# A change to a kernel

A Trainium2 kernel in raw Bass. Each change is traced through the code before it is run; then its result is given, and at the end why.

## The inputs

From the reference program:

~~~python
D_MODEL = 1024
BATCH = 1
SEQ = 256
DEPTH = 1
CHUNK = 64
D_MIX = D_MODEL
ATTN_HEADS = 8
ATTN_KV_HEADS = 2
HEAD_DIM = 64
ATTN_GROUP = ATTN_HEADS // ATTN_KV_HEADS
WINDOW = 128
WIN_CHUNKS = WINDOW // CHUNK
BAND = (WIN_CHUNKS + 1) * CHUNK
D_ATTN = ATTN_HEADS * HEAD_DIM
D_KV = ATTN_KV_HEADS * HEAD_DIM
POOL_WINDOWS = (2, 4, 8, 16)
POOL_GROUPS = len(POOL_WINDOWS)
D_POOL = D_MIX - D_ATTN
POOL_GROUP_DIM = D_POOL // POOL_GROUPS
D_IN = D_ATTN + 2 * D_KV + D_POOL
REL_BUCKETS = 32
REL_MAX_DIST = 128
PEER_KEYS = 128
PEER_EXPERTS = PEER_KEYS * PEER_KEYS
PEER_HEADS = 8
PEER_TOPK = 16
PEER_QDIM = 256
PEER_HALF = PEER_QDIM // 2
PEER_TOKEN_BLOCK = 128
EPS = 1e-6
NEG_INF = -1e30
N_HEADS = 8
HEAD_DIM_2 = D_MODEL // N_HEADS
ATTN_WIDTH = N_HEADS * HEAD_DIM_2
ROT_DIM = HEAD_DIM_2 // 4
ROPE_THETA = 500000.0
MOBA_BLOCK = 256
MOBA_TOPK = 3
Q_CHUNK = 32
LRU_WIDTH = D_MODEL
LRU_BLOCKS = 4
LRU_BLOCK_WIDTH = LRU_WIDTH // LRU_BLOCKS
CONV_WIDTH = 4
LRU_C = 8.0
def setup_inputs(seed=0):
    out = dict(first_inputs(seed))
    for name, value in second_inputs(seed + 1).items():
        if name != "x":
            out[name + "_2"] = value
    return out
def setup_inputs(seed=0):
    import zlib
    import numpy as np
    out = dict(_drawn_inputs(seed))
    spreads = {}
    factors = {'norm1_g': 3.441,
     'q_norm_g': 8.0,
     'k_norm_g': 8.0,
     'attn_sinks': 8.0,
     'pool_scale': 11.863,
     'norm2_g': 56.696,
     'b_rg_a_2': 64.0,
     'b_rg_i_2': 64.0,
     'rel_bias': 3.382,
     'attn_pre_norm_2': 6.232,
     'attn_post_norm_2': 32.027,
     'conv_b_2': 43.223,
     'mlp_pre_norm_2': 28.8,
     'mlp_post_norm_2': 33.855}
    for name, (base, spread) in spreads.items():
        noise = np.random.default_rng([zlib.crc32(name.encode()), seed]).standard_normal(out[name].shape)
        drawn = base * np.exp(spread * noise) if base else spread * noise
        out[name] = jnp.asarray(drawn.astype(out[name].dtype))
    for name, factor in factors.items():
        out[name] = (out[name] * factor).astype(out[name].dtype)
    return out
~~~

## The kernel

This version passes the check below. Parts that the changes do not touch are left out, as marked.

~~~python
import math
from contextlib import ExitStack
import numpy as np
import concourse.bass as bass
from concourse import mybir
F32 = mybir.dt.float32
F32R = mybir.dt.float32r
U32 = mybir.dt.uint32
ALU = mybir.AluOpType
ACT = mybir.ActivationFunctionType
AX = mybir.AxisListType.X
P = 128
SEQ = 256
NT = SEQ // P
D = 1024
NC_ = D // P
EPS = 1e-6
NEG = -1e30
FLT_LOW = -3.0e38
HEADS = 8
KV = 2
HD = 64
QK_COLS = (HEADS + KV) * HD
CHUNK = 64
REL_LO = -(P + P - 1)
REL_N = 384
POOL_WINDOWS = (2, 4, 8, 16)
PAD = 16
PH = 8
TOPK = 16
NKEYS = 128
SLOTS = NT * TOPK
TOPK_STAGES = 17
ROT = 32
HD2 = 128
RING = 4
SPLIT = 4
AHEAD = 3
SPLIT_FIRST = 27
GRING = 8
W_Q, W_KV, W_P, W_OUT, W_PQ = 0, 4, 6, 10, 18
W_QK2, W_XG2, W_V2, W_GATES = 34, 50, 66, 74
W_BA, W_BL, W_OUT2, W_MLP, W_END = 90, 98, 106, 114, 178
F_P, F_PQ, F_QK2, F_XG2, F_RG, F_GATES = 0, 4, 20, 36, 52, 68
F_BA, F_BL, F_UP = 84, 92, 100
C_N1, C_PS, C_AP, C_CW, C_CB, C_BA, C_BI, C_LAM, C_MP, C_END = 0, 8, 12, 20, 52, 60, 68, 76, 84, 92
def bc(ap, axis, n):
    a = ap.unsqueeze(axis)
    shape = list(a.shape)
    shape[axis] = n
    return a.broadcast_to(shape)
def build(nc, A, out):
    ctx = ExitStack()
    with ctx:
        def sb(name, shape, dt=F32):
            return ctx.enter_context(nc.sbuf_tensor(name, shape, dt))
        def sem(name):
            return ctx.enter_context(nc.semaphore(name))
        ps = ctx.enter_context(nc.psum_tensor("ps", [P, 8, 512], F32))
        def banks(b, n=1):
            return ps[:, b:b + n, :].rearrange("p b n -> p (b n)")
        ring = sb("ring", [P, RING, 1024])
        x = sb("x", [P, NT, D])
        xn = sb("xn", [P, NT, D])
        w_hl = sb("w_hl", [P, SPLIT, 2, 1024], F32R)
        xT = sb("xT", [P, 2, NC_, SEQ], F32R)
        with nc.sbuf_tensor("arena", [P, 16384], F32) as arena:
# ... lines 68 to 71 left out
        bias = sb("bias", [P, HEADS, SEQ])
        causal = sb("causal", [P, SEQ])
        prob = sb("prob", [P, 3072])
        row_gain = sb("row_gain", [P, D])
        ident = sb("ident", [P, P])
# ... lines 77 to 81 left out
        rel_sb = sb("rel_sb", [32, HEADS])
        iota16 = sb("iota16", [P, TOPK])
        ssq = sb("ssq", [P, NT])
        msq = sb("msq", [P, NT])
        root = sb("root", [P, NT])
        rinv = sb("rinv", [P, NT])
        qk_ss = sb("qk_ss", [P, 2 * 10])
# ... lines 89 to 99 left out
        def view(buf, at, *dims):
            n = math.prod(dims)
            names = " ".join(f"d{i}" for i in range(len(dims)))
            return buf[:, at:at + n].rearrange(
                f"p ({names}) -> p {names}", **{f"d{i}": v for i, v in enumerate(dims)})
# ... lines 105 to 133 left out
        def prob_group(b, g):
            if b == 0:
                return arena[:, 2560 + 512 * g:3072 + 512 * g]
            if g < 4:
                return arena[:, 2048 + 512 * g:2560 + 512 * g]
            return bias[:, 2 * g - 8:2 * g - 6, :].rearrange("p a b -> p (a b)")
# ... lines 140 to 163 left out
        rel_dram = nc.dram_tensor("rel_scratch", (HEADS, P, REL_N), F32).ap()
# ... lines 165 to 167 left out
        w_ready = [sem(f"w_ready{i}") for i in range(RING)]
        w_used, w_hi, w_lo, rgw_ld = map(sem, ("w_used", "w_hi", "w_lo", "rgw_ld"))
        const_ready = sem("const_ready")
        sq_done, ms_done, root_done, inv_done = map(sem, ("sq_done", "ms_done", "root_done", "inv_done"))
        xn_done, tr_done, xT_act, xT_dve = map(sem, ("xn_done", "tr_done", "xT_act", "xT_dve"))
        rel_mm, rel_cp = sem("rel_mm"), sem("rel_cp")
        qksq_done, v1_done, qkms, qkroot, qkinv_s, qk_scaled, qn_done = map(
            sem, ("qksq_done", "v1_done", "qkms", "qkroot", "qkinv_s", "qk_scaled", "qn_done"))
        rg_done, proj_evac, gated_evac = map(sem, ("rg_done", "proj_evac", "gated_evac"))
# ... lines 177 to 180 left out
            sem, ("s_done", "s_evac", "mx_step", "negm_done", "exp_done", "den_step", "p_done"))
        pT_done, pT_evac, pv_done, o_evac, oT_done, aT_done, aT_lo = map(
            sem, ("pT_done", "pT_evac", "pv_done", "o_evac", "oT_done", "aT_done", "aT_lo"))
        mlp_done, mix_added = sem("mlp_done"), sem("mix_added")
        spx, spa = sem("spx"), sem("spa")
        sc_done, sc_evac = sem("sc_done"), sem("sc_evac")
        tk = sem("tk")
# ... lines 188 to 197 left out
        post_step, hid_done = map(sem, ("post_step", "hid_done"))
        def hold(eng, s, value):
            eng.wait_ge(s, value)
            eng.sem_inc(passed[eng.engine], 1)
# ... lines 202 to 204 left out
        def _(sp_):
            for t in range(NT):
                sp_.dma_start(x[:, t, :], A["x"][:, t, :]).then_inc(x_ld[t], 16)
            for n in range(RING):
                sp_.dma_start(ring[:, n, :], A["weights"][n]).then_inc(w_ready[n], 16)
            groups = (W_END - RING) // RING
            with sp_.Fori(0, groups) as j:
                for s in range(RING):
                    sp_.wait_ge(w_lo, j * RING + (s + 1))
                    sp_.dma_start(ring[:, s, :], A["weights"][RING * (j + 1) + s]).then_inc(w_ready[s], 16)
            for n in range(RING * (groups + 1), W_END):
                sp_.wait_ge(w_lo, n - RING + 1)
                sp_.dma_start(ring[:, n % RING, :], A["weights"][n]).then_inc(w_ready[n % RING], 16)
        @block.gpsimd
        def _(pool):
            pool.memset(ident[:], 0.0).then_inc(const_ready, 1)
            pool.memset(zeros[:], 0.0).then_inc(const_ready, 1)
            pool.memset(causal[:], 0.0).then_inc(const_ready, 1)
            pool.iota(iota16[:], [[1, TOPK]], base=0, channel_multiplier=0,
                      allow_small_or_imprecise_dtypes=True).then_inc(const_ready, 1)
            pool.memset(pp[:, :, 0:PAD], 0.0).then_inc(const_ready, 1)
            pool.wait_ge(const_ready, 5)
            pool.affine_select(out=ident[:], in_=ident[:], compare_op=ALU.not_equal, fill=1.0, base=0,
                               pattern=[[-1, P]], channel_multiplier=1).then_inc(const_ready, 1)
            pool.affine_select(out=causal[:], in_=causal[:], compare_op=ALU.is_ge, fill=NEG, base=P,
                               pattern=[[-1, SEQ]], channel_multiplier=1).then_inc(const_ready, 1)
            def split_lo(n, i=None):
                if i is None:
                    pool.wait_ge(w_hi, n + 1)
                else:
                    hold(pool, w_hi, i * 8 + (n + 1))
                pool.tensor_tensor(w_hl[:, n % SPLIT, 1, :], ring[:, n % RING, :],
                                   w_hl[:, n % SPLIT, 0, :].bitcast(F32), ALU.subtract).then_inc(w_lo, 1)
            with pool.Fori(0, SPLIT_FIRST // 8) as i:
                for n in range(8):
                    split_lo(n, i)
            for n in range(SPLIT_FIRST // 8 * 8, SPLIT_FIRST):
                split_lo(n)
            def gather(h, c):
                n = h * SLOTS + c
                if n >= GRING:
                    pool.wait_ge(v_used, n - GRING + 1)
                pool.indirect_dma_start(uv_ring[:, n % GRING, :], None, A["peer_uv"],
                                        bass.IndirectOffsetOnAxis(idx_all[:, h, c:c + 1], 0))\
                    .then_inc(uv_ready[n % GRING], 16)
            for h in range(PH):
                pool.wait_ge(tk, (h + 1) * TOPK_STAGES)
                for c in range(SLOTS):
                    gather(h, c)
                    n = SPLIT_FIRST + c - 1
                    if h == 0 and SPLIT_FIRST <= n < W_QK2:
                        split_lo(n)
            with pool.Fori(0, (W_END - W_QK2) // 8) as i:
                for n in range(W_QK2, W_QK2 + 8):
                    split_lo(n, i)
        @block.scalar
        def _(act):
# ... lines 262 to 269 left out
            act.dma_start(subk[:], A["subkeys"]).then_inc(srow_ld, 16)
            def square_sum(t, src):
                act.activation(xn[:, t, :], src, ACT.Square, accum_out=ssq[:, t:t + 1]).then_inc(sq_done, 1)
            def square_root(r):
                act.wait_ge(ms_done, r + 1)
                act.activation(root[:], msq[:], ACT.Sqrt).then_inc(root_done, 1)
            def split_hi(n, i=None, step=8):
                def at(value, scale):
                    return value if i is None else i * scale + value
                act.wait_ge(w_ready[n % RING], at(16 * (n // RING + 1), step // RING * 16))
                if n >= SPLIT:
                    act.wait_ge(w_used, at(n - SPLIT + 1, step))
                act.activation(w_hl[:, n % SPLIT, 0, :], ring[:, n % RING, :], ACT.Identity).then_inc(w_hi, 1)
            def evac_xT(k, gain):
                for c in range(NC_):
                    if c % 2 == 0:
                        act.wait_ge(tr_done, 4 * k + c // 2 + 1)
                    i = act.activation(xT[:, 0, c, :], banks(0, 4)[:, c * SEQ:(c + 1) * SEQ], ACT.Identity,
                                       scale=1.0 if gain is None else cols[:, gain + c:gain + c + 1])
                    if c % 2:
                        i.then_inc(xT_act, 1)
            def evac_proj(f, dst, func=ACT.Identity, bias=0.0):
                return act.activation(dst, banks(f % 2)[:, 0:SEQ], func, bias=bias)
            def loop_evac(f0, n0, i, m, dst, func=ACT.Identity):
                split_hi(n0 + m + AHEAD, i)
                act.wait_ge(w_used, i * 8 + (n0 + m + 1))
                act.activation(dst, banks((f0 + m) % 2)[:, 0:SEQ], func).then_inc(proj_evac, 1)
            act.wait_ge(x_ld[0], 16)
            square_sum(0, x[:, 0, :])
            square_root(0)
            for n in range(3):
                split_hi(n)
            act.wait_ge(cols_ld, 16)
            act.wait_ge(spx, 2)
            act.activation(sp[:, 1, :], sp[:, 0, :], ACT.Exp).then_inc(spa, 1)
            evac_xT(0, C_N1)
            act.wait_ge(rel_mm, 1)
            act.copy(rel_tab[0:HEADS, :], banks(7)[0:HEADS, 0:REL_N]).then_inc(rel_cp, 1)
            act.wait_ge(rel_cp, 1)
# ... lines 309 to 332 left out
            def prob_view(t):
                k = P * (t + 1)
                return prob[:, 1024 * t:1024 * t + HEADS * k].rearrange("p (h k) -> p h k", h=HEADS)
# ... lines 336 to 346 left out
            def evac_probT(b):
                for g in range(6):
                    act.wait_ge(pT_done, 6 * b + g + 1)
                    act.copy(prob_group(b, g), banks(4 * b + g % 2)).then_inc(pT_evac, 1)
# ... lines 351 to 358 left out
            for t in range(NT):
                act.wait_ge(oT_done, t + 1)
                act.activation(yT[:, 0, 0:4, t * P:(t + 1) * P],
                               banks(t).rearrange("p (c n) -> p c n", c=4), ACT.Identity).then_inc(aT_done, 1)
            for n in range(W_OUT + AHEAD + 5, W_PQ + AHEAD):
                split_hi(n)
            for t in range(NT):
                act.wait_ge(mix_added, t + 1)
                act.activation(xn[:, t, :], x[:, t, :], ACT.Square, accum_out=ssq[:, t:t + 1]).then_inc(sq_done, 1)
            square_root(1)
            evac_xT(1, None)
            def queries(i):
                def query(m):
                    split_hi(W_PQ + 8 * i + m + AHEAD)
                    act.wait_ge(w_used, i * 8 + (W_PQ + m + 1))
                    act.activation(qpT[:, m // 2 % 2, m % 2, :], banks((F_PQ + m) % 2)[:, 0:SEQ],
                                   ACT.Identity).then_inc(proj_evac, 1)
                def scores_out(hh):
                    act.wait_ge(sc_done, i * 4 + (hh + 1))
                    act.activation(sc_all[:, i * 4 + hh, :],
                                   banks(6 + hh % 2), ACT.Identity).then_inc(sc_evac, 1)
                for m in range(8):
                    query(m)
                    if m % 2 == 0 and m:
                        scores_out(m // 2 - 1)
                scores_out(3)
            def gate_exps(h):
                act.wait_ge(tk, h * TOPK_STAGES + 10)
                if h >= 2:
                    act.wait_ge(gates_done, h - 1)
                for t in range(NT):
                    act.activation(ex[:, h % 2, t, :], best[:, t, :], ACT.Exp, bias=nbest[:, t:t + 1],
                                   accum_out=exs[:, h % 2, t:t + 1]).then_inc(ex_done, 1)
            def x2_square(t):
                act.wait_ge(x2_done, t + 1)
                act.activation(xn[:, t, :], x[:, t, :], ACT.Square, accum_out=ssq[:, t:t + 1]).then_inc(sq_done, 1)
            def pair_weights(h, p):
                n = h * SLOTS + 2 * p
                act.wait_ge(dots_done, n + 2)
                act.activation(gel[:, n:n + 2], acts[:, n:n + 2], ACT.Gelu).then_inc(gel_done, 1)
                act.wait_ge(w_done, n // 2 + 1)
                for m in (n, n + 1):
                    if m >= GRING:
                        act.wait_ge(v_used, m - GRING + 1)
                    act.activation(diag[:, m % GRING, :], ident[:], ACT.Identity,
                                   scale=wts[:, m:m + 1]).then_inc(diag_made, 1)
# ... lines 405 to 411 left out
                        gate_exps(h + 1)
                    if h == PH - 1 and p == 12:
                        x2_square(0)
            x2_square(1)
            square_root(2)
            act.dma_start(rg_w, A["rg_weights"]).then_inc(rgw_ld, 16)
            act.dma_start(rope_cos, A["rope_cos"]).then_inc(cst_ld, 16)
            act.dma_start(rope_sin, A["rope_sin"]).then_inc(cst_ld, 16)
            act.dma_start(row_gain[:], A["attn_post"].broadcast_to([P, D])).then_inc(row_ld, 16)
            evac_xT(2, C_AP)
            with act.Fori(0, 2) as i:
                for m in range(8):
                    loop_evac(F_QK2, W_QK2, i, m, projT[:, bass.ds(i * 8 + m, 1), :].rearrange("p a b -> p (a b)"))
# ... lines 425 to 450 left out
            def gate_evacs(first):
                for m in range(first, first + 8):
                    split_hi(W_GATES + m + AHEAD)
                    act.wait_ge(w_used, W_GATES + m + 1)
                    evac_proj(F_GATES + m, projT[:, 32 + m, :], ACT.Sigmoid).then_inc(proj_evac, 1)
# ... lines 456 to 464 left out
            gate_evacs(8)
            for n in range(W_BA + AHEAD, W_MLP + AHEAD):
                split_hi(n)
            act.wait_ge(w_used, W_OUT2 + 8)
            square_sum(0, banks(4, 2))
            square_sum(1, banks(6, 2))
            square_root(3)
            for t in range(NT):
                act.wait_ge(post_step, 2 * t + 2)
                act.activation(xn[:, t, :], x[:, t, :], ACT.Square, accum_out=ssq[:, t:t + 1]).then_inc(sq_done, 1)
            act.dma_start(row_gain[:], A["mlp_post"].broadcast_to([P, D])).then_inc(row_ld, 16)
            square_root(4)
            evac_xT(3, C_MP)
            def mlp_turn(i):
                for m in range(16):
                    if not isinstance(i, int):
                        split_hi(W_MLP + m + AHEAD, i, 16)
                    elif W_MLP + 16 * i + m + AHEAD < W_END:
                        split_hi(W_MLP + 16 * i + m + AHEAD)
                    if m < 8:
                        act.wait_ge(w_used, i * 16 + (W_MLP + m + 1))
                        act.activation(hid[:, m, :], banks((F_UP + m) % 2)[:, 0:SEQ], ACT.Relu).then_inc(proj_evac, 1)
            with act.Fori(0, 3) as i:
                mlp_turn(i)
            mlp_turn(3)
            act.wait_ge(mlp_done, 1)
            square_sum(0, banks(4, 2))
            square_sum(1, banks(6, 2))
            square_root(5)
            for t in range(NT):
                act.wait_ge(post_step, 4 + 2 * t + 2)
                act.dma_start(out[t], x[:, t, :]).then_inc(out_st, 16)
            act.wait_ge(out_st, 16 * NT)
        @block.vector
        def _(dve):
            def rstd(r):
                dve.wait_ge(sq_done, 2 * (r + 1))
                dve.tensor_scalar(msq[:], ssq[:], 1.0 / D, EPS, ALU.mult, ALU.add).then_inc(ms_done, 1)
                dve.wait_ge(root_done, r + 1)
                dve.reciprocal(rinv[:], root[:]).then_inc(inv_done, 1)
                dve.wait_ge(inv_done, r + 1)
            def normalised(with_gain=False):
                for t in range(NT):
                    if with_gain:
                        dve.scalar_tensor_tensor(out=xn[:, t, :], in0=x[:, t, :], scalar=rinv[:, t:t + 1],
                                                 in1=row_gain[:], op0=ALU.mult, op1=ALU.mult).then_inc(xn_done, 1)
                    else:
                        dve.tensor_scalar(xn[:, t, :], x[:, t, :], rinv[:, t:t + 1], None,
                                          ALU.mult).then_inc(xn_done, 1)
            def split_lo(pair, c, src):
                return dve.tensor_tensor(pair[:, 1, c, :], src, pair[:, 0, c, :].bitcast(F32), ALU.subtract)
            def evac_xT(k, gain):
                for c in range(NC_):
                    if c % 2 == 0:
                        dve.wait_ge(xT_act, 4 * k + c // 2 + 1)
                    src = banks(0, 4)[:, c * SEQ:(c + 1) * SEQ]
                    i = dve.scalar_tensor_tensor(out=xT[:, 1, c, :], in0=src,
                                                 scalar=1.0 if gain is None else cols[:, gain + c:gain + c + 1],
                                                 in1=xT[:, 0, c, :].bitcast(F32), op0=ALU.mult, op1=ALU.subtract)
                    if c % 2:
                        i.then_inc(xT_dve, 1)
            dve.wait_ge(x_ld[1], 16)
            dve.tensor_tensor_reduce(xn[:, 1, :], x[:, 1, :], x[:, 1, :], 1.0, 0.0, ALU.mult, ALU.add,
                                     ssq[:, 1:2]).then_inc(sq_done, 1)
            rstd(0)
            normalised()
            dve.wait_ge(cols_ld, 16)
            lam = cols[:, C_LAM:C_LAM + 8]
            count = [0]
            def chain(i):
                count[0] += 1
                i.then_inc(spx, 1)
                dve.wait_ge(spx, count[0])
            chain(dve.tensor_scalar(sp[:, 2, :], lam, -1.0, None, ALU.mult))
            dve.tensor_tensor(sp[:, 0, :], lam, sp[:, 2, :], ALU.min).then_inc(spx, 1)
            count[0] += 1
            evac_xT(0, C_N1)
            dve.wait_ge(spa, 1)
            chain(dve.tensor_scalar(sp[:, 3, :], sp[:, 1, :], 2.0, None, ALU.add))
            chain(dve.reciprocal(sp[:, 4, :], sp[:, 3, :]))
# ... lines 545 to 599 left out
            def prob_view(t):
                k = P * (t + 1)
                return prob[:, 1024 * t:1024 * t + HEADS * k].rearrange("p (h k) -> p h k", h=HEADS)
# ... lines 603 to 642 left out
            for t in range(NT):
                dve.wait_ge(aT_done, t + 1)
                dve.tensor_tensor(yT[:, 1, 0:4, t * P:(t + 1) * P], banks(t).rearrange("p (c n) -> p c n", c=4),
                                  yT[:, 0, 0:4, t * P:(t + 1) * P].bitcast(F32), ALU.subtract).then_inc(aT_lo, 1)
            dve.wait_ge(w_used, W_OUT + 8)
            for t in range(NT):
                dve.tensor_tensor(x[:, t, :], x[:, t, :], banks(4 + 2 * t, 2), ALU.add).then_inc(mix_added, 1)
            rstd(1)
            dve.wait_ge(row_ld, 16)
            normalised(with_gain=True)
            evac_xT(1, None)
            LANES = [(r, r // 2, r % 2) for r in range(4)]
            def topk_stage(h, stage):
                if stage == 0:
# ... lines 657 to 715 left out
            def topk(h):
                for stage in range(TOPK_STAGES):
                    topk_stage(h, stage)
            def make_gates(h):
                dve.wait_ge(ex_done, (h + 1) * NT)
                dve.reciprocal(exr[:, h % 2, :], exs[:, h % 2, :]).then_inc(gt_step, 1)
                dve.wait_ge(gt_step, h + 1)
                dve.tensor_tensor(gates[:, h % 2, :].rearrange("p (t k) -> p t k", t=NT), ex[:, h % 2],
                                  bc(exr[:, h % 2, :], 2, TOPK), ALU.mult).then_inc(gates_done, 1)
            def expert_dots(h, p):
                for c in (2 * p, 2 * p + 1):
                    n = h * SLOTS + c
                    u = uv_ring[:, n % GRING, 0:D]
                    dve.wait_ge(uv_ready[n % GRING], 16 * (n // GRING + 1))
                    dve.tensor_tensor_reduce(u, u, xn[:, c // TOPK, :], 1.0, 0.0, ALU.mult, ALU.add,
                                             acts[:, n:n + 1]).then_inc(dots_done, 1)
                    if h < PH - 1 and c < TOPK_STAGES:
                        topk_stage(h + 1, c)
            def pair_weights(h, p):
                n = h * SLOTS + 2 * p
                dve.wait_ge(gates_done, h + 1)
                dve.wait_ge(gel_done, n // 2 + 1)
                dve.tensor_tensor(wts[:, n:n + 2], gates[:, h % 2, 2 * p:2 * p + 2], gel[:, n:n + 2],
                                  ALU.mult).then_inc(w_done, 1)
            def add_experts(t):
                dve.wait_ge(v_used, PH * SLOTS - (NT - 1 - t) * TOPK)
                dve.tensor_tensor(x[:, t, :], x[:, t, :], banks(2 + 2 * t, 2), ALU.add).then_inc(x2_done, 1)
# ... lines 743 to 750 left out
                if h < PH - 1:
                    make_gates(h + 1)
            add_experts(1)
            rstd(2)
            normalised()
            evac_xT(2, C_AP)
            dve.wait_ge(cst_ld, 80)
            for n in range(2):
                rows = projT[0:ROT, 8 * n:8 * n + 8, :]
# ... lines 760 to 821 left out
                dve.wait_ge(merged_done, 3 * m + 2)
                split_lo(yT, m, projT[:, 32 + m, :]).then_inc(merged_done, 1)
            def post_norm(r, n):
                rstd(r)
                for t in range(NT):
                    dve.scalar_tensor_tensor(out=xn[:, t, :], in0=banks(4 + 2 * t, 2), scalar=rinv[:, t:t + 1],
                                             in1=row_gain[:], op0=ALU.mult, op1=ALU.mult).then_inc(post_step, 1)
                    dve.wait_ge(post_step, 4 * n + 2 * t + 1)
                    dve.tensor_tensor(x[:, t, :], x[:, t, :], xn[:, t, :], ALU.add).then_inc(post_step, 1)
            dve.wait_ge(row_ld, 32)
            post_norm(3, 0)
            rstd(4)
            normalised()
            evac_xT(3, C_MP)
            with dve.Fori(0, 4) as i:
                for m in range(8):
                    dve.wait_ge(proj_evac, i * 8 + (F_BA + m + 1))
                    dve.tensor_tensor(hid[:, m, :], hid[:, m, :], hid[:, m, :], ALU.mult).then_inc(hid_sq, 1)
                    dve.wait_ge(hid_sq, i * 16 + (2 * m + 1))
# ... lines 841 to 844 left out
            post_norm(5, 1)
        @block.tensor
        def _(pe):
            def transposes(k):
                for t in range(NT):
                    pe.wait_ge(xn_done, 2 * k + t + 1)
                    for c in range(NC_):
                        i = pe.transpose(banks(0, 4)[:, c * SEQ + t * P:c * SEQ + (t + 1) * P],
                                         xn[:, t, c * P:(c + 1) * P], ident[:])
                        if t == NT - 1 and c % 2 == 1:
                            i.then_inc(tr_done, 1)
            def weight(n, turn=None):
                pe.wait_ge(w_lo, n + 1 if turn is None else turn * 8 + (n + 1))
                return w_hl[:, n % SPLIT]
            def matmul3(dst, lhs, rhs, start, stop):
                pe.matmul(dst, lhs[0], rhs[0], start=start, stop=False)
                pe.matmul(dst, lhs[0], rhs[1], start=False, stop=False)
                return pe.matmul(dst, lhs[1], rhs[0], start=False, stop=stop)
            def parts(pair, *where):
                return [pair[(slice(None), k) + where] for k in range(2)]
            def product(f, n, rhs, wait, turn=None):
                w = weight(n, turn)
                wait()
                for c in range(NC_):
                    i = matmul3(banks(f % 2)[:, 0:SEQ], parts(w, slice(c * P, (c + 1) * P)), rhs(c),
                                c == 0, c == NC_ - 1)
                i.then_inc(w_used, 1)
            xTc = lambda c: parts(xT, c, slice(None))
            def fresh_xTc(k):
                def chunk(c):
                    if c % 2 == 0:
                        pe.wait_ge(xT_dve, 4 * k + c // 2 + 1)
                    return xTc(c)
                return chunk
            yTc = lambda c: parts(yT, c, slice(None))
            evacuated = lambda f, turn=None: (lambda: pe.wait_ge(
                proj_evac, f - 1 if turn is None else turn * 8 + (f - 1)))
            def row_product(n, lhs, first, last):
                w = weight(n)
                for t in range(NT):
                    for half in range(2):
                        i = matmul3(banks(4 + 2 * t + half), lhs(t), parts(w, slice(half * 512, (half + 1) * 512)),
                                    first, last)
                i.then_inc(w_used, 1)
            pe.wait_ge(const_ready, 7)
            pe.wait_ge(cst_ld, 48)
            pe.matmul(banks(7)[0:HEADS, 0:REL_N], rel_sb[:], onehot[:], start=True, stop=True).then_inc(rel_mm, 1)
            transposes(0)
            pe.wait_ge(rel_cp, 1)
            for n in range(4):
                w = weight(W_Q + n)
                for cc in range(2):
                    c = 2 * n + cc
                    if cc == 0:
                        pe.wait_ge(xT_dve, n + 1)
                    for t in range(NT):
                        i = matmul3(banks(4 + t), parts(xT, c, slice(t * P, (t + 1) * P)),
                                    parts(w, slice(cc * 512, (cc + 1) * 512)), c == 0, c == 7)
# ... lines 903 to 938 left out
            def prob_view(t):
                k = P * (t + 1)
                return prob[:, 1024 * t:1024 * t + HEADS * k].rearrange("p (h k) -> p h k", h=HEADS)
            GROUPS = [(0, 0, 0), (0, 0, 1), (1, 0, 0), (1, 0, 1), (1, 1, 0), (1, 1, 1)]
# ... lines 943 to 970 left out
            pe.wait_ge(aT_lo, 2)
            for c in range(4):
                row_product(W_OUT + 4 + c, lambda t: parts(yT, c, slice(t * P, (t + 1) * P)), False, c == 3)
            transposes(1)
            with pe.Fori(0, 2) as i:
                def key_scores(m):
                    hh, p = m // 2, m % 2
                    pe.wait_ge(proj_evac, i * 8 + (F_PQ + m + 1))
                    if hh >= 2 and p == 0:
                        pe.wait_ge(sc_evac, i * 4 + (hh - 1))
                    for t in range(NT):
                        j = pe.matmul(banks(6 + hh % 2)[:, (2 * t + p) * P:(2 * t + p + 1) * P],
                                      qpT[:, hh % 2, p, t * P:(t + 1) * P],
                                      subk[:, bass.ds(i * 8 + m, 1), :].rearrange("p a b -> p (a b)"),
                                      start=True, stop=True)
                    if p == 1:
                        j.then_inc(sc_done, 1)
# ... lines 988 to 992 left out
            def open_sums(b):
                for n in range(4):
                    j = pe.matmul(banks(b + n), zeros[:, 0:P], zeros[:], start=True, stop=False)
                return j
            def close_sums(b, count=4):
                for n in range(count):
                    j = pe.matmul(banks(b + n), zeros[:, 0:P], zeros[:], start=False, stop=True)
                return j
# ... lines 1001 to 1006 left out
                                      uv_ring[:, n % GRING, D + half * 512:D + (half + 1) * 512],
                                      start=(h == 0 and c % TOPK == 0), stop=(h == PH - 1 and c % TOPK == TOPK - 1))
                    j.then_inc(v_used, 1)
            transposes(2)
            with pe.Fori(0, 2) as i:
                for m in range(8):
                    product(F_QK2 + m, W_QK2 + m, fresh_xTc(2) if m == 0 else xTc, evacuated(F_QK2 + m, i), i)
            def swapped_rows(n):
                pe.wait_ge(proj_evac, F_QK2 + 8 * n + 8)
                if n:
                    pe.wait_ge(rope_step, 1)
                for hp in range(4):
                    i = pe.matmul(banks(4 + hp)[0:ROT], swap[:],
                                  projT[0:ROT, 8 * n + 2 * hp:8 * n + 2 * hp + 2, :].rearrange("p a b -> p (a b)"),
                                  start=True, stop=True)
                i.then_inc(swp_done, 1)
# ... lines 1023 to 1074 left out
            for c in range(NC_):
                pe.wait_ge(merged_done, 3 * c + 3)
                row_product(W_OUT2 + c, lambda t: parts(yT, c, slice(t * P, (t + 1) * P)), c == 0, c == 7)
            transposes(3)
            pe.wait_ge(gated_evac, 16)
            open_sums(4)
            with pe.Fori(0, 4) as i:
                for m in range(8):
                    product(F_UP + m, W_MLP + m, fresh_xTc(3) if m == 0 else xTc, lambda: pe.wait_ge(proj_evac, i * 8 + (F_UP + m - 17)), 2 * i)
                for m in range(8):
                    w = weight(W_MLP + 8 + m, 2 * i)
                    pe.wait_ge(hid_done, i * 8 + (m + 1))
                    for t in range(NT):
                        for half in range(2):
                            j = matmul3(banks(4 + 2 * t + half), parts(yT, m, slice(t * P, (t + 1) * P)),
                                        parts(w, slice(half * 512, (half + 1) * 512)), False, False)
                    j.then_inc(w_used, 1)
            close_sums(4).then_inc(mlp_done, 1)
def t5_buckets():
    rel = REL_LO + np.arange(REL_N)
    n = np.abs(rel)
    large = 8 + (np.log(np.maximum(n, 1).astype(np.float32) / np.float32(8)) / np.float32(math.log(16))
                 * np.float32(8)).astype(np.int32)
    return np.where(rel > 0, 16, 0) + np.where(n < 8, n, np.minimum(large, 15))
def feature_tiles(w):
    k, n = w.shape
    return w.reshape(k // P, P, n // P, P).transpose(2, 1, 0, 3).reshape(n // P, P, k)
def kernel(**inputs):
# ... lines 1103 to 1127 left out
    def column(name):
        return g[name][0].reshape(-1, P).T
# ... lines 1130 to 1163 left out
    for name, a in arrays.items():
        a = np.ascontiguousarray(a)
        feed[f"in_{name}"] = a
        aps[name] = nc.dram_tensor(f"in_{name}", a.shape, mybir.dt.from_np(a.dtype), kind="ExternalInput").ap()
    out = nc.dram_tensor("out_x", (NT, P, D), F32, kind="ExternalOutput").ap()
# ... lines 1169 to 1172 left out
~~~

## The check

Each version is built for the chip and then run in the instruction-level simulator with its race detector on. The run must end, and the outputs must be finite and agree with the reference within bounds. A version can fail by a data race, a semaphore race, a deadlock, NaN or inf, wrong values, a read of memory that it has not written, or a refusal by the build. The simulator fills memory that was never written with NaN and refuses most reads of bytes that still belong to an earlier tile.

## Change 1, to the kernel above

~~~diff
--- before.py
+++ after.py
@@ -82,7 +82,8 @@
         rel_sb = sb("rel_sb", [32, HEADS])
         iota16 = sb("iota16", [P, TOPK])
         ssq = sb("ssq", [P, NT])
-        msq = sb("msq", [P, NT])
+        root_spare = sb("root_spare", [P, 1])
+        eps_col = sb("eps_col", [P, 1])
         root = sb("root", [P, NT])
         rinv = sb("rinv", [P, NT])
         qk_ss = sb("qk_ss", [P, 2 * 10])
@@ -168,7 +169,8 @@
         w_ready = [sem(f"w_ready{i}") for i in range(RING)]
         w_used, w_hi, w_lo, rgw_ld = map(sem, ("w_used", "w_hi", "w_lo", "rgw_ld"))
         const_ready = sem("const_ready")
-        sq_done, ms_done, root_done, inv_done = map(sem, ("sq_done", "ms_done", "root_done", "inv_done"))
+        spare_set = sem("spare_set")
+        sq_done, root_done, inv_done = map(sem, ("sq_done", "root_done", "inv_done"))
         xn_done, tr_done, xT_act, xT_dve = map(sem, ("xn_done", "tr_done", "xT_act", "xT_dve"))
         rel_mm, rel_cp = sem("rel_mm"), sem("rel_cp")
         qksq_done, v1_done, qkms, qkroot, qkinv_s, qk_scaled, qn_done = map(
@@ -181,7 +183,7 @@
             sem, ("s_done", "s_evac", "mx_step", "negm_done", "exp_done", "den_step", "p_done"))
         pT_done, pT_evac, pv_done, o_evac, oT_done, aT_done, aT_lo = map(
             sem, ("pT_done", "pT_evac", "pv_done", "o_evac", "oT_done", "aT_done", "aT_lo"))
-        mlp_done, mix_added = sem("mlp_done"), sem("mix_added")
+        mix_added = sem("mix_added")
         spx, spa = sem("spx"), sem("spa")
         sc_done, sc_evac = sem("sc_done"), sem("sc_evac")
         tk = sem("tk")
@@ -220,6 +222,8 @@
             pool.memset(ident[:], 0.0).then_inc(const_ready, 1)
             pool.memset(zeros[:], 0.0).then_inc(const_ready, 1)
             pool.memset(causal[:], 0.0).then_inc(const_ready, 1)
+            pool.memset(root_spare[:], 0.0).then_inc(spare_set, 1)
+            pool.memset(eps_col[:], EPS).then_inc(spare_set, 1)
             pool.iota(iota16[:], [[1, TOPK]], base=0, channel_multiplier=0,
                       allow_small_or_imprecise_dtypes=True).then_inc(const_ready, 1)
             pool.memset(pp[:, :, 0:PAD], 0.0).then_inc(const_ready, 1)
@@ -270,9 +274,12 @@
             act.dma_start(subk[:], A["subkeys"]).then_inc(srow_ld, 16)
             def square_sum(t, src):
                 act.activation(xn[:, t, :], src, ACT.Square, accum_out=ssq[:, t:t + 1]).then_inc(sq_done, 1)
-            def square_root(r):
-                act.wait_ge(ms_done, r + 1)
-                act.activation(root[:], msq[:], ACT.Sqrt).then_inc(root_done, 1)
+            def load_root_table():
+                act.activation(root_spare[:], root_spare[:], ACT.Sqrt)
+            def square_root(r, t):
+                act.wait_ge(sq_done, 2 * r + t + 1 if r else 2)
+                act.activation(root[:, t:t + 1], ssq[:, t:t + 1], ACT.Sqrt, bias=eps_col[:],
+                               scale=1.0 / D).then_inc(root_done, 1)
             def split_hi(n, i=None, step=8):
                 def at(value, scale):
                     return value if i is None else i * scale + value
@@ -280,13 +287,14 @@
                 if n >= SPLIT:
                     act.wait_ge(w_used, at(n - SPLIT + 1, step))
                 act.activation(w_hl[:, n % SPLIT, 0, :], ring[:, n % RING, :], ACT.Identity).then_inc(w_hi, 1)
-            def evac_xT(k, gain):
-                for c in range(NC_):
-                    if c % 2 == 0:
-                        act.wait_ge(tr_done, 4 * k + c // 2 + 1)
-                    i = act.activation(xT[:, 0, c, :], banks(0, 4)[:, c * SEQ:(c + 1) * SEQ], ACT.Identity,
+            def evac_xT(k, t, gain, chunks=range(NC_)):
+                for c in chunks:
+                    if c % 4 == 0:
+                        act.wait_ge(tr_done, 4 * k + 2 * t + c // 4 + 1)
+                    i = act.activation(xT[:, 0, c, t * P:(t + 1) * P],
+                                       banks(2 * t, 2)[:, c * P:(c + 1) * P], ACT.Identity,
                                        scale=1.0 if gain is None else cols[:, gain + c:gain + c + 1])
-                    if c % 2:
+                    if c % 4 == 3:
                         i.then_inc(xT_act, 1)
             def evac_proj(f, dst, func=ACT.Identity, bias=0.0):
                 return act.activation(dst, banks(f % 2)[:, 0:SEQ], func, bias=bias)
@@ -294,15 +302,19 @@
                 split_hi(n0 + m + AHEAD, i)
                 act.wait_ge(w_used, i * 8 + (n0 + m + 1))
                 act.activation(dst, banks((f0 + m) % 2)[:, 0:SEQ], func).then_inc(proj_evac, 1)
+            act.wait_ge(spare_set, 2)
+            load_root_table()
             act.wait_ge(x_ld[0], 16)
             square_sum(0, x[:, 0, :])
-            square_root(0)
+            for t in range(NT):
+                square_root(0, t)
             for n in range(3):
                 split_hi(n)
             act.wait_ge(cols_ld, 16)
             act.wait_ge(spx, 2)
             act.activation(sp[:, 1, :], sp[:, 0, :], ACT.Exp).then_inc(spa, 1)
-            evac_xT(0, C_N1)
+            for t in range(NT):
+                evac_xT(0, t, C_N1)
             act.wait_ge(rel_mm, 1)
             act.copy(rel_tab[0:HEADS, :], banks(7)[0:HEADS, 0:REL_N]).then_inc(rel_cp, 1)
             act.wait_ge(rel_cp, 1)
@@ -362,11 +374,13 @@
                                banks(t).rearrange("p (c n) -> p c n", c=4), ACT.Identity).then_inc(aT_done, 1)
             for n in range(W_OUT + AHEAD + 5, W_PQ + AHEAD):
                 split_hi(n)
+            load_root_table()
             for t in range(NT):
                 act.wait_ge(mix_added, t + 1)
                 act.activation(xn[:, t, :], x[:, t, :], ACT.Square, accum_out=ssq[:, t:t + 1]).then_inc(sq_done, 1)
-            square_root(1)
-            evac_xT(1, None)
+                square_root(1, t)
+            for t in range(NT):
+                evac_xT(1, t, None)
             def queries(i):
                 def query(m):
                     split_hi(W_PQ + 8 * i + m + AHEAD)
@@ -412,13 +426,16 @@
                         gate_exps(h + 1)
                     if h == PH - 1 and p == 12:
                         x2_square(0)
+            load_root_table()
             x2_square(1)
-            square_root(2)
+            for t in range(NT):
+                square_root(2, t)
             act.dma_start(rg_w, A["rg_weights"]).then_inc(rgw_ld, 16)
             act.dma_start(rope_cos, A["rope_cos"]).then_inc(cst_ld, 16)
             act.dma_start(rope_sin, A["rope_sin"]).then_inc(cst_ld, 16)
             act.dma_start(row_gain[:], A["attn_post"].broadcast_to([P, D])).then_inc(row_ld, 16)
-            evac_xT(2, C_AP)
+            for t in range(NT):
+                evac_xT(2, t, C_AP)
             with act.Fori(0, 2) as i:
                 for m in range(8):
                     loop_evac(F_QK2, W_QK2, i, m, projT[:, bass.ds(i * 8 + m, 1), :].rearrange("p a b -> p (a b)"))
@@ -465,16 +482,20 @@
             gate_evacs(8)
             for n in range(W_BA + AHEAD, W_MLP + AHEAD):
                 split_hi(n)
+            load_root_table()
             act.wait_ge(w_used, W_OUT2 + 8)
             square_sum(0, banks(4, 2))
             square_sum(1, banks(6, 2))
-            square_root(3)
+            for t in range(NT):
+                square_root(3, t)
             for t in range(NT):
                 act.wait_ge(post_step, 2 * t + 2)
                 act.activation(xn[:, t, :], x[:, t, :], ACT.Square, accum_out=ssq[:, t:t + 1]).then_inc(sq_done, 1)
             act.dma_start(row_gain[:], A["mlp_post"].broadcast_to([P, D])).then_inc(row_ld, 16)
-            square_root(4)
-            evac_xT(3, C_MP)
+            for t in range(NT):
+                square_root(4, t)
+            for t in range(NT):
+                evac_xT(3, t, C_MP)
             def mlp_turn(i):
                 for m in range(16):
                     if not isinstance(i, int):
@@ -487,47 +508,47 @@
             with act.Fori(0, 3) as i:
                 mlp_turn(i)
             mlp_turn(3)
-            act.wait_ge(mlp_done, 1)
+            act.wait_ge(w_used, W_END)
             square_sum(0, banks(4, 2))
             square_sum(1, banks(6, 2))
-            square_root(5)
+            for t in range(NT):
+                square_root(5, t)
             for t in range(NT):
                 act.wait_ge(post_step, 4 + 2 * t + 2)
                 act.dma_start(out[t], x[:, t, :]).then_inc(out_st, 16)
             act.wait_ge(out_st, 16 * NT)
         @block.vector
         def _(dve):
-            def rstd(r):
-                dve.wait_ge(sq_done, 2 * (r + 1))
-                dve.tensor_scalar(msq[:], ssq[:], 1.0 / D, EPS, ALU.mult, ALU.add).then_inc(ms_done, 1)
-                dve.wait_ge(root_done, r + 1)
-                dve.reciprocal(rinv[:], root[:]).then_inc(inv_done, 1)
-                dve.wait_ge(inv_done, r + 1)
-            def normalised(with_gain=False):
-                for t in range(NT):
-                    if with_gain:
-                        dve.scalar_tensor_tensor(out=xn[:, t, :], in0=x[:, t, :], scalar=rinv[:, t:t + 1],
-                                                 in1=row_gain[:], op0=ALU.mult, op1=ALU.mult).then_inc(xn_done, 1)
-                    else:
-                        dve.tensor_scalar(xn[:, t, :], x[:, t, :], rinv[:, t:t + 1], None,
-                                          ALU.mult).then_inc(xn_done, 1)
+            def rstd(r, t):
+                dve.wait_ge(root_done, 2 * r + t + 1)
+                dve.reciprocal(rinv[:, t:t + 1], root[:, t:t + 1]).then_inc(inv_done, 1)
+                dve.wait_ge(inv_done, 2 * r + t + 1)
+            def normalised(t, with_gain=False):
+                if with_gain:
+                    dve.scalar_tensor_tensor(out=xn[:, t, :], in0=x[:, t, :], scalar=rinv[:, t:t + 1],
+                                             in1=row_gain[:], op0=ALU.mult, op1=ALU.mult).then_inc(xn_done, 1)
+                else:
+                    dve.tensor_scalar(xn[:, t, :], x[:, t, :], rinv[:, t:t + 1], None,
+                                      ALU.mult).then_inc(xn_done, 1)
             def split_lo(pair, c, src):
                 return dve.tensor_tensor(pair[:, 1, c, :], src, pair[:, 0, c, :].bitcast(F32), ALU.subtract)
-            def evac_xT(k, gain):
-                for c in range(NC_):
-                    if c % 2 == 0:
-                        dve.wait_ge(xT_act, 4 * k + c // 2 + 1)
-                    src = banks(0, 4)[:, c * SEQ:(c + 1) * SEQ]
-                    i = dve.scalar_tensor_tensor(out=xT[:, 1, c, :], in0=src,
+            def evac_xT(k, t, gain, chunks=range(NC_)):
+                for c in chunks:
+                    if c % 4 == 0:
+                        dve.wait_ge(xT_act, 4 * k + 2 * t + c // 4 + 1)
+                    src = banks(2 * t, 2)[:, c * P:(c + 1) * P]
+                    i = dve.scalar_tensor_tensor(out=xT[:, 1, c, t * P:(t + 1) * P], in0=src,
                                                  scalar=1.0 if gain is None else cols[:, gain + c:gain + c + 1],
-                                                 in1=xT[:, 0, c, :].bitcast(F32), op0=ALU.mult, op1=ALU.subtract)
-                    if c % 2:
+                                                 in1=xT[:, 0, c, t * P:(t + 1) * P].bitcast(F32),
+                                                 op0=ALU.mult, op1=ALU.subtract)
+                    if c % 4 == 3:
                         i.then_inc(xT_dve, 1)
             dve.wait_ge(x_ld[1], 16)
             dve.tensor_tensor_reduce(xn[:, 1, :], x[:, 1, :], x[:, 1, :], 1.0, 0.0, ALU.mult, ALU.add,
                                      ssq[:, 1:2]).then_inc(sq_done, 1)
-            rstd(0)
-            normalised()
+            for t in range(NT):
+                rstd(0, t)
+                normalised(t)
             dve.wait_ge(cols_ld, 16)
             lam = cols[:, C_LAM:C_LAM + 8]
             count = [0]
@@ -538,7 +559,8 @@
             chain(dve.tensor_scalar(sp[:, 2, :], lam, -1.0, None, ALU.mult))
             dve.tensor_tensor(sp[:, 0, :], lam, sp[:, 2, :], ALU.min).then_inc(spx, 1)
             count[0] += 1
-            evac_xT(0, C_N1)
+            for t in range(NT):
+                evac_xT(0, t, C_N1)
             dve.wait_ge(spa, 1)
             chain(dve.tensor_scalar(sp[:, 3, :], sp[:, 1, :], 2.0, None, ALU.add))
             chain(dve.reciprocal(sp[:, 4, :], sp[:, 3, :]))
@@ -647,10 +669,12 @@
             dve.wait_ge(w_used, W_OUT + 8)
             for t in range(NT):
                 dve.tensor_tensor(x[:, t, :], x[:, t, :], banks(4 + 2 * t, 2), ALU.add).then_inc(mix_added, 1)
-            rstd(1)
             dve.wait_ge(row_ld, 16)
-            normalised(with_gain=True)
-            evac_xT(1, None)
+            for t in range(NT):
+                rstd(1, t)
+                normalised(t, with_gain=True)
+            for t in range(NT):
+                evac_xT(1, t, None)
             LANES = [(r, r // 2, r % 2) for r in range(4)]
             def topk_stage(h, stage):
                 if stage == 0:
@@ -751,9 +775,11 @@
                 if h < PH - 1:
                     make_gates(h + 1)
             add_experts(1)
-            rstd(2)
-            normalised()
-            evac_xT(2, C_AP)
+            for t in range(NT):
+                rstd(2, t)
+                normalised(t)
+            for t in range(NT):
+                evac_xT(2, t, C_AP)
             dve.wait_ge(cst_ld, 80)
             for n in range(2):
                 rows = projT[0:ROT, 8 * n:8 * n + 8, :]
@@ -822,17 +848,19 @@
                 dve.wait_ge(merged_done, 3 * m + 2)
                 split_lo(yT, m, projT[:, 32 + m, :]).then_inc(merged_done, 1)
             def post_norm(r, n):
-                rstd(r)
                 for t in range(NT):
+                    rstd(r, t)
                     dve.scalar_tensor_tensor(out=xn[:, t, :], in0=banks(4 + 2 * t, 2), scalar=rinv[:, t:t + 1],
                                              in1=row_gain[:], op0=ALU.mult, op1=ALU.mult).then_inc(post_step, 1)
                     dve.wait_ge(post_step, 4 * n + 2 * t + 1)
                     dve.tensor_tensor(x[:, t, :], x[:, t, :], xn[:, t, :], ALU.add).then_inc(post_step, 1)
             dve.wait_ge(row_ld, 32)
             post_norm(3, 0)
-            rstd(4)
-            normalised()
-            evac_xT(3, C_MP)
+            for t in range(NT):
+                rstd(4, t)
+                normalised(t)
+            for t in range(NT):
+                evac_xT(3, t, C_MP)
             with dve.Fori(0, 4) as i:
                 for m in range(8):
                     dve.wait_ge(proj_evac, i * 8 + (F_BA + m + 1))
@@ -845,14 +873,13 @@
             post_norm(5, 1)
         @block.tensor
         def _(pe):
-            def transposes(k):
-                for t in range(NT):
-                    pe.wait_ge(xn_done, 2 * k + t + 1)
-                    for c in range(NC_):
-                        i = pe.transpose(banks(0, 4)[:, c * SEQ + t * P:c * SEQ + (t + 1) * P],
-                                         xn[:, t, c * P:(c + 1) * P], ident[:])
-                        if t == NT - 1 and c % 2 == 1:
-                            i.then_inc(tr_done, 1)
+            def transposes(k, t):
+                pe.wait_ge(xn_done, 2 * k + t + 1)
+                for c in range(NC_):
+                    i = pe.transpose(banks(2 * t, 2)[:, c * P:(c + 1) * P],
+                                     xn[:, t, c * P:(c + 1) * P], ident[:])
+                    if c % 4 == 3:
+                        i.then_inc(tr_done, 1)
             def weight(n, turn=None):
                 pe.wait_ge(w_lo, n + 1 if turn is None else turn * 8 + (n + 1))
                 return w_hl[:, n % SPLIT]
@@ -873,7 +900,7 @@
             def fresh_xTc(k):
                 def chunk(c):
                     if c % 2 == 0:
-                        pe.wait_ge(xT_dve, 4 * k + c // 2 + 1)
+                        pe.wait_ge(xT_dve, 4 * k + 2 + c // 4 + 1)
                     return xTc(c)
                 return chunk
             yTc = lambda c: parts(yT, c, slice(None))
@@ -889,14 +916,15 @@
             pe.wait_ge(const_ready, 7)
             pe.wait_ge(cst_ld, 48)
             pe.matmul(banks(7)[0:HEADS, 0:REL_N], rel_sb[:], onehot[:], start=True, stop=True).then_inc(rel_mm, 1)
-            transposes(0)
+            for t in range(NT):
+                transposes(0, t)
             pe.wait_ge(rel_cp, 1)
             for n in range(4):
                 w = weight(W_Q + n)
                 for cc in range(2):
                     c = 2 * n + cc
                     if cc == 0:
-                        pe.wait_ge(xT_dve, n + 1)
+                        pe.wait_ge(xT_dve, 2 + n // 2 + 1)
                     for t in range(NT):
                         i = matmul3(banks(4 + t), parts(xT, c, slice(t * P, (t + 1) * P)),
                                     parts(w, slice(cc * 512, (cc + 1) * 512)), c == 0, c == 7)
@@ -971,7 +999,8 @@
             pe.wait_ge(aT_lo, 2)
             for c in range(4):
                 row_product(W_OUT + 4 + c, lambda t: parts(yT, c, slice(t * P, (t + 1) * P)), False, c == 3)
-            transposes(1)
+            for t in range(NT):
+                transposes(1, t)
             with pe.Fori(0, 2) as i:
                 def key_scores(m):
                     hh, p = m // 2, m % 2
@@ -1007,7 +1036,8 @@
                                       uv_ring[:, n % GRING, D + half * 512:D + (half + 1) * 512],
                                       start=(h == 0 and c % TOPK == 0), stop=(h == PH - 1 and c % TOPK == TOPK - 1))
                     j.then_inc(v_used, 1)
-            transposes(2)
+            for t in range(NT):
+                transposes(2, t)
             with pe.Fori(0, 2) as i:
                 for m in range(8):
                     product(F_QK2 + m, W_QK2 + m, fresh_xTc(2) if m == 0 else xTc, evacuated(F_QK2 + m, i), i)
@@ -1075,21 +1105,23 @@
             for c in range(NC_):
                 pe.wait_ge(merged_done, 3 * c + 3)
                 row_product(W_OUT2 + c, lambda t: parts(yT, c, slice(t * P, (t + 1) * P)), c == 0, c == 7)
-            transposes(3)
+            for t in range(NT):
+                transposes(3, t)
             pe.wait_ge(gated_evac, 16)
-            open_sums(4)
-            with pe.Fori(0, 4) as i:
+            for i in range(4):
                 for m in range(8):
-                    product(F_UP + m, W_MLP + m, fresh_xTc(3) if m == 0 else xTc, lambda: pe.wait_ge(proj_evac, i * 8 + (F_UP + m - 17)), 2 * i)
+                    turn = W_MLP + 16 * i
+                    product(F_UP + m, turn + m, fresh_xTc(3) if i == 0 and m == 0 else xTc,
+                            lambda: pe.wait_ge(proj_evac, 8 * i + F_UP + m - 17))
                 for m in range(8):
-                    w = weight(W_MLP + 8 + m, 2 * i)
-                    pe.wait_ge(hid_done, i * 8 + (m + 1))
+                    w = weight(turn + 8 + m)
+                    pe.wait_ge(hid_done, 8 * i + m + 1)
                     for t in range(NT):
                         for half in range(2):
                             j = matmul3(banks(4 + 2 * t + half), parts(yT, m, slice(t * P, (t + 1) * P)),
-                                        parts(w, slice(half * 512, (half + 1) * 512)), False, False)
+                                        parts(w, slice(half * 512, (half + 1) * 512)),
+                                        i == 0 and m == 0, i == 3 and m == 7)
                     j.then_inc(w_used, 1)
-            close_sums(4).then_inc(mlp_done, 1)
 def t5_buckets():
     rel = REL_LO + np.arange(REL_N)
     n = np.abs(rel)
~~~

### Trace

1. Hunks in order.
- SBUF: `msq` [P,2] goes; `root_spare` and `eps_col`, both [P,1], come.
- Semaphores: `ms_done` and `mlp_done` go, `spare_set` comes.
- Pool: two memsets, each incrementing `spare_set`.
- ACT: `load_root_table`; `square_root(r, t)` folds in scale and eps; `evac_xT` works per t on banks 2t and 2t+1; the final wait becomes `w_used >= W_END`.
- DVE: `rstd`, `normalised` and `evac_xT` work per t; `rinv` and `root` are used by column; `row_ld` is waited for earlier.
- PE: `transposes(k, t)` with a new PSUM layout, new `xT_dve` thresholds, and the MLP loop unrolled with start/stop flags replacing the zero matmuls.

2. New constants. Pool writes `root_spare` and `eps_col`, and ACT runs `act.wait_ge(spare_set, 2)` before reading either. The two increments come from one engine and both are required. `const_ready` still gets ident, zeros, causal, iota and pp, which is 5, then 2 more, so the waits for 5 and 7 hold. The bias is a [P,1] fp32 SBUF pointer and the scale an immediate, a form that the Trainium skill (ScalarE: Activation LUTs) gives for ACTIVATE. sqrt(ssq/1024 + 1e-6) is the old value.

3. Can the repeated in-place `root_spare` activation race with itself? Each call reads what the previous call wrote, and the call has no increment. Between call 1 and call 2, ACT increments `root_done` and later waits for `tr_done`, which descends from it through DVE and PE. PSUM's page in the Trainium skill calls ScalarE's queue strict FIFO, and the code before the change already lets an odd chunk's increment cover the even chunk. Later calls have comparable round trips (`x2_done`, `w_used`) between them. The value stays sqrt(0)=0.

4. `sq_done`. Round 0: ACT and DVE each add 1, and `square_root(0, t)` waits for 2 in both columns, so either arrival order is safe. Round 1: `square_root(1,0)` waits for 3 and `square_root(1,1)` for 4, and only ACT increments from here on. Round 5 waits for 11 and 12. From round 1 on each wait follows its square in ACT's program, so it can be met, and each wait covers the accumulator's write before the read.

5. `root_done` and `inv_done`. `rstd(r,t)` waits for 2r+t+1: 1, 2 in round 0; 7, 8 in round 3; 11, 12 in round 5. ACT adds two a round. The reciprocal of column t is waited for before its use as a scalar. Could ACT overwrite `root` before DVE has read it? Round 1 follows `mix_added`, round 2 `x2_done`, round 3 `w_used >= W_OUT2 + 8`, round 4 `post_step` 4, round 5 `w_used` 178. Each is downstream of the preceding round's reciprocals.

6. Waits lost with `ms_done`. DVE no longer waits for `sq_done`. At round 0 it reads `x[:,0,:]` without its own wait for `x_ld[0]`; `root_done >= 1` comes after ACT's wait for that load and after ACT's write of `xn[:,0]`. At round 2 the ACT DMAs of `rg_w`, `rope_cos`, `rope_sin` and `row_gain` once followed `ms_done`. They now follow `x2_square(1)`, which waits for `x2_done` 2; DVE reaches that only after `v_used` 256 and all its dots. Nothing useful is lost: the remaining DVE instruction before `ms_done` only touched `ssq` and `msq`.

7. Round 1 overlap. DVE normalises `xn[:,0]` while ACT squares into `xn[:,1]`, so the halves are disjoint. `normalised(1)` waits for `root_done` 4. The `row_ld` wait moved ahead of `rstd(1,0)`: could its DMA lie behind something DVE must do? ACT has no DMA between its old `square_root(1)` and `evac_xT(1)`, and that evacuation needed this normalisation, so the load had to be issued earlier already. No cycle forms.

8. Transpose layout. For t=0, c=0..3 write bank 0 and c=4..7 bank 1; for t=1, banks 2 and 3. Each bank ends with one `tr_done`. For k=0 the values are 1,2,3,4; for k=3, 13..16. ACT at t=1, c=4, k=3 waits for 12+2+1+1=16, matching. Can ACT and DVE meet in one bank? ACT signals `xT_act` at c%4==3, after its last read of the bank; DVE starts there only then. PE is already in later banks. Slices `xT[:, :, c, t*P:(t+1)*P]` together fill all 256 columns.

9. PE consumers. `fresh_xTc(k)` at c=0 waits for 4k+3: t=0 complete, and t=1 chunks 0..3. At c=4 it waits for 4k+4. The Q loop waits for 3,3,4,4 with n=0..3, covering c=0..7. Might product m=0 overwrite bank 0 while it is being read? At 4k+3 DVE has finished banks 0, 1 and 2, and ACT finished them before. Product m=1 uses bank 1. Bank 3 has no new writer before 4k+4 is reached.

10. Do early transposes hit live banks? `transposes(1,0)` waits for `xn_done` 3, after both DVE mixing adds and after `aT_lo`; the earlier bank 0/1 readers are done. `transposes(2,0)` waits for 5, which follows `add_experts(1)`, so banks 2 to 5 have been read. `transposes(3,0)` waits for 7, after the whole of `post_norm(3, 0)`, so banks 4 to 7 are free too.

11. MLP indices. i=0,m=0: n=114, slot 2, `w_lo` 115, `proj_evac` 83. i=2,m=3: n=149, slot 1, `w_lo` 150; the old form gave 4*8+118=150 and slot 117%4=1. i=3,m=7 second half: n=177, `w_lo` 178. `hid_done` reaches 32. `proj_evac` at m=2 asks for 85, the first MLP evacuation over 84 earlier ones. Fresh xT is needed only at i=0.

12. Accumulation flags. The first `matmul3` for each of banks 4..7 at i=0,m=0 has start on its first part only; it covers all 128 partitions and 512 columns. The later two parts and all other chunks add. No other group shares these banks; products use 0 and 1. Stop falls on the last part at i=3,m=7. The zero opening is unnecessary, and `open_sums` stays for the experts.

13. Final wait. `w_used` is one per weight tile: 114+64=178=`W_END`, attached to the last matmul of the last bank. Matmuls complete in program order, so ACT's reads of 4..7 are ordered. DVE's `post_norm(5, 1)` reads only after `root_done` 11, issued after both ACT sums.

14. `post_norm` per t: `post_step` counts are unchanged. ACT's square of `x[:,0]` into `xn[:,0]` waits for `post_step` 2, while DVE works on column 1. `normalised` in round 4 waits for `root_done` 9 and 10, after both squares.

15. Left-out lines (softmax, topk_stage, part of the projections) could hold another user of a removed name; the printed lines show none. SBUF growth is a few bytes at most and no total can be formed.

16. Weighing: no fault was found on any schedule. The riskiest new access is product m=0 writing bank 0 while the halves of xT are still being split; `pe.wait_ge(xT_dve, 4 * k + 2 + c // 4 + 1)` closes it. The forecast is a pass.

Verdict before the run: it passes the check (chance of passing: 88 in 100).

### Result

The version passed the check.

## Why change 1 passed

A near version failed with a data race:

~~~text
PsumBankConflict: PSUM bank conflict (core 0): Activation READ(ps) and the earlier PE WRITE(ps) both use PSUM bank 0, partitions 0-31, and nothing orders them: the earlier instruction is PE instruction #11 and engine Activation is only synchronized with PE instructions through #3.
Prior Instruction I-5292 :  PE Matmult out=[dt.float32@ps_set+384:[[4096, 128], [1, 128]]] in=[dt.float32@ident_set:[[128, 128], [1, 128]], dt.float32@xn_set+1152:[[2048, 128], [1, 128]]] start_tensor_calc=True stop_tensor_calc=True is_transpose=True tile_size=(128, 128) tile_position=(0, 0)  update:S[tr_done]++1
[cut]
~~~

From that version to this one (the hunks that bear on the fault; 2 others are left out):

~~~diff
--- before.py
+++ after.py
@@ -290,10 +290,10 @@
             def evac_xT(k, t, gain, chunks=range(NC_)):
                 for c in chunks:
-                    if c % 2 == 0:
-                        act.wait_ge(tr_done, 8 * k + 4 * t + c // 2 + 1)
+                    if c % 4 == 0:
+                        act.wait_ge(tr_done, 4 * k + 2 * t + c // 4 + 1)
                     i = act.activation(xT[:, 0, c, t * P:(t + 1) * P],
-                                       banks(0, 4)[:, c * SEQ + t * P:c * SEQ + (t + 1) * P], ACT.Identity,
+                                       banks(2 * t, 2)[:, c * P:(c + 1) * P], ACT.Identity,
                                        scale=1.0 if gain is None else cols[:, gain + c:gain + c + 1])
-                    if c % 2:
+                    if c % 4 == 3:
                         i.then_inc(xT_act, 1)
             def evac_proj(f, dst, func=ACT.Identity, bias=0.0):
@@ -535,12 +535,12 @@
             def evac_xT(k, t, gain, chunks=range(NC_)):
                 for c in chunks:
-                    if c % 2 == 0:
-                        dve.wait_ge(xT_act, 8 * k + 4 * t + c // 2 + 1)
-                    src = banks(0, 4)[:, c * SEQ + t * P:c * SEQ + (t + 1) * P]
+                    if c % 4 == 0:
+                        dve.wait_ge(xT_act, 4 * k + 2 * t + c // 4 + 1)
+                    src = banks(2 * t, 2)[:, c * P:(c + 1) * P]
                     i = dve.scalar_tensor_tensor(out=xT[:, 1, c, t * P:(t + 1) * P], in0=src,
                                                  scalar=1.0 if gain is None else cols[:, gain + c:gain + c + 1],
                                                  in1=xT[:, 0, c, t * P:(t + 1) * P].bitcast(F32),
                                                  op0=ALU.mult, op1=ALU.subtract)
-                    if c % 2:
+                    if c % 4 == 3:
                         i.then_inc(xT_dve, 1)
             dve.wait_ge(x_ld[1], 16)
@@ -877,7 +877,7 @@
                 pe.wait_ge(xn_done, 2 * k + t + 1)
                 for c in range(NC_):
-                    i = pe.transpose(banks(0, 4)[:, c * SEQ + t * P:c * SEQ + (t + 1) * P],
+                    i = pe.transpose(banks(2 * t, 2)[:, c * P:(c + 1) * P],
                                      xn[:, t, c * P:(c + 1) * P], ident[:])
-                    if c % 2 == 1:
+                    if c % 4 == 3:
                         i.then_inc(tr_done, 1)
             def weight(n, turn=None):
~~~

The easiest break is the split of evacuation by `t`. ACT now copies token tile 0 while PE still transposes tile 1, so the two tiles need different PSUM banks. `banks(2 * t, 2)[:, c * P:(c + 1) * P]` gives that: tile 0 fills banks 0 and 1, tile 1 fills 2 and 3. The increment at `c % 4 == 3` comes with the last transpose into a bank, so ACT enters only finished banks, and DVE follows ACT bank by bank through `xT_act`.

The near version kept `c * SEQ + t * P`, which puts both tiles of chunks 0 and 1 in bank 0. The message names the PE write: `ps_set+384` is 1*256+128, and `xn_set+1152` is 1024+128, so c=1, t=1. Counting the relative-bias matmul as #1, tile 0 takes #2 to #9 and this transpose is #11. ACT was synchronized through #3, the transpose whose increment met `tr_done` 1. Its read is thus likely tile 0's first chunk.

The rule is in the message and in the Trainium skill's PSUM page: two engines may not use one bank and quadrant at once, even at disjoint columns. The page says a TensorE write against a ScalarE read raises `PSUM_COLLISION`; the near version on a chip is not run. The kernel before the change shared banks too, but incremented `tr_done` only at `t == NT - 1`.

The trace in hindsight. The forecast was right. Step 8 decided it: it placed tile 0 in banks 0 and 1 and tile 1 in 2 and 3, with one `tr_done` as each bank ends, and checked that ACT and DVE do not meet. Recounted, the steps that carry the forecast hold. Step 12's remark that `open_sums` stays for the experts is not supported: the printed expert matmuls carry their own flags, `start=(h == 0 and c % TOPK == 0)`, and no printed line calls `open_sums` for them. The MLP flags do not rest on that remark. Step 16 named the product's reuse of bank 0 as the riskiest access, while the near run shows the ACT read beside tile 1's transposes to be the fragile place; step 8 had already closed that. The pass bears out, in the simulator, the answers to the doubts on the early transposes (step 10), the MLP flags (step 12) and the in-place `root_spare` (step 3). Step 15 left unprinted users of removed names open; the build and run settle that.

To carry over. When a PSUM evacuation is split so that one half is read while PE writes the other, check that the halves lie in different banks and that each increment comes with the last write to a bank; disjoint columns are not enough.
